# A change to a kernel

A Trainium2 kernel in Tile. Each change is traced through the code before it is run; then its result is given, and at the end why.

## The inputs

From the reference program:

~~~python
D_MODEL = 1024
BATCH = 1
SEQ = 512
DEPTH = 2
D_MIX = D_MODEL
M_WIDTH = D_MIX // 2
M_HEADDIM = 64
M_HEADS = M_WIDTH // M_HEADDIM
M_GROUPS = 2
M_HPG = M_HEADS // M_GROUPS
M_STATE = 128
M_CONV = 4
M_CHUNK = 128
M_CONV_DIM = M_WIDTH + 2 * M_GROUPS * M_STATE
M_PROJ = M_WIDTH + M_CONV_DIM + M_HEADS
S_WIDTH = D_MIX // 4
S_GROUP_CH = 16
S_GROUPS = S_WIDTH // S_GROUP_CH
S_STATE = 64
R_WIDTH = D_MIX - M_WIDTH - S_WIDTH
R_HEADDIM = 64
R_HEADS = R_WIDTH // R_HEADDIM
R_DECAY_LORA = 32
R_AAA_LORA = 32
R_GATE_LORA = 64
R_PROJ = 3 * R_WIDTH + R_DECAY_LORA + R_AAA_LORA + R_GATE_LORA
D_IN = M_PROJ + S_WIDTH + R_PROJ
D_FF = 2816
NORM_EPS = 1e-5
RWKV_GN_EPS = 64e-5
MACARON_WEIGHT = 0.5
kernel_name = 'hybrid_ssd_s5_rwkv7_macaron'
_first_inputs = setup_inputs
_narrow_inputs = setup_inputs
~~~

The reference program's inputs, by name, type and shape:

~~~text
x: float32 [1, 512, 1024]
ffn1_norm: float32 [2, 1024]
ffn1_wg: float32 [2, 1024, 2816]
ffn1_wu: float32 [2, 1024, 2816]
ffn1_wd: float32 [2, 2816, 1024]
mix_norm: float32 [2, 1024]
w_in: float32 [2, 1024, 2696]
w_out: float32 [2, 1024, 1024]
m_A_log: float32 [2, 8]
m_dt_bias: float32 [2, 8]
m_conv_w: float32 [2, 1024, 4]
m_conv_b: float32 [2, 1024]
m_D: float32 [2, 8]
m_norm_w: float32 [2, 512]
s_A_re: float32 [2, 16, 64]
s_A_im: float32 [2, 16, 64]
s_B_re: float32 [2, 16, 64, 16]
s_B_im: float32 [2, 16, 64, 16]
s_C_re: float32 [2, 16, 16, 64]
s_C_im: float32 [2, 16, 16, 64]
s_log_dt: float32 [2, 16]
s_D: float32 [2, 256]
s_glu_w: float32 [2, 256, 256]
s_glu_b: float32 [2, 256]
r_mu: float32 [2, 896]
r_w0: float32 [2, 256]
r_w2: float32 [2, 32, 256]
r_a0: float32 [2, 256]
r_a2: float32 [2, 32, 256]
r_g2: float32 [2, 64, 256]
r_k_k: float32 [2, 256]
r_k_a: float32 [2, 256]
r_r_k: float32 [2, 4, 64]
r_gn_w: float32 [2, 256]
r_gn_b: float32 [2, 256]
ffn2_norm: float32 [2, 1024]
ffn2_wg: float32 [2, 1024, 2816]
ffn2_wu: float32 [2, 1024, 2816]
ffn2_wd: float32 [2, 2816, 1024]
final_norm: float32 [1024]
~~~

## The kernel

This version passes the check below. Parts that the changes do not touch are left out, as marked.

~~~python
from contextlib import ExitStack
import numpy as np
import concourse.bass as bass
import concourse.tile as tile
from concourse import mybir
F32 = mybir.dt.float32
F32R = mybir.dt.float32r
I32 = mybir.dt.int32
AF = mybir.ActivationFunctionType
ALU = mybir.AluOpType
ADD, SUB, MUL, MAX, MIN = ALU.add, ALU.subtract, ALU.mult, ALU.max, ALU.min
PSUM = bass.MemoryType.PSUM
DRAM = bass.MemoryType.DRAM
L = 512
D = 1024
KD = D // 128
FF = 2816
KF = FF // 128
PARTS = ((0, 4), (4, 4), (8, 4), (12, 4), (16, 3), (19, 3))
EPS = 1e-5
EM = 0.6065306597126334
TAGS = {
    "x": (1024, 4), "hh": (512, 8), "hl": (512, 8),
    "raw": (1024, 3), "whi": (1024, 3), "wlo": (1024, 3),
    "rstd": (512, 1), "gain": (32, 2),
    "up": (515, 2), "tm": (512, 1), "kk": (512, 1), "sq": (512, 1), "y": (512, 1), "w": (512, 1),
    "sg": (512, 1), "g": (1024, 1), "p": (1056, 3), "kr": (512, 1), "bon": (1024, 1), "yf": (1024, 1),
    "bk": (2048, 1), "qr": (2048, 1), "bh": (2048, 1), "QG": (2048, 1), "ES": (2048, 1),
    "b0": (1024, 1), "b1": (1024, 1), "b2": (1024, 1), "b3": (1024, 1), "b4": (1024, 1), "b5": (1024, 1),
    "b6": (1024, 1),
}
BANKS = {"mm": 3, "mr": 2, "mc": 1, "ms": 2}
CB = {}
PB = {}
def constants():
# ... lines 36 to 39 left out
    parts = [
        ("ident", p == f),
        ("tri", p <= f),
        ("low", p > f),
# ... lines 44 to 62 left out
def pack(parts, where):
    o = 0
    for n, a in parts:
        where[n] = (o, a.shape[1])
        o += a.shape[1]
    return np.concatenate([a for _, a in parts], 1)
def layout(z):
    n = z["w_in"].shape[0]
    col = lambda v: v.reshape(-1, 128).T
    rep = lambda v: np.tile(v.reshape(1, -1), (128, 1))
# ... lines 73 to 108 left out
    def tiles(w):
        k, m = w.shape[1:]
        return w.reshape(n, k // 128, 128, m // 128, 128).transpose(0, 3, 2, 1, 4)
# ... lines 112 to 127 left out
class Kernel:
    def __init__(self, tc, a, out):
        self.tc, self.nc, self.a, self.out = tc, tc.nc, a, out
    def t(self, tag, shape, dt=F32):
        n, bufs = TAGS[tag]
        v = self.sb.tile([128, n], dt, tag=tag, name=tag, bufs=bufs)
        f = 1
        for s in shape[1:]:
            f *= s
        assert f <= n, (tag, shape)
        v = v[0:shape[0], 0:f]
        if len(shape) == 3:
            v = v.rearrange("p (a b) -> p a b", b=shape[2])
        elif len(shape) == 4:
            v = v.rearrange("p (a b c) -> p a b c", b=shape[2], c=shape[3])
        return v
    def x_tiles(self):
        return [q for _ in range(KD // 2) for q in (lambda x: (x[:, 0], x[:, 1]))(self.t("x", [128, 2, L]))]
    def small(self, name, shape, dt=F32):
        return self.sb.tile(list(shape), dt, tag=name, name=name, bufs=1)
    def bank(self, tag, *shape):
        v = self.ps.tile([128, 512], F32, tag=tag, name=tag, bufs=BANKS[tag])
        if not shape:
            return v
        f = 1
        for s in shape:
            f *= s
        v = v[:, 0:f]
        if len(shape) == 2:
            return v.rearrange("p (a b) -> p a b", b=shape[1])
        if len(shape) == 3:
            return v.rearrange("p (a b c) -> p a b c", b=shape[1], c=shape[2])
        return v
    def k(self, n):
        o, w = CB[n]
        return self.cst[:, o:o + w]
    def p(self, n, j=None):
        o, w = PB[n]
        return self.P[:, o:o + w] if j is None else self.P[:, o + j:o + j + 1]
    def gn(self, n, j):
        o = PB[n][0]
        return self.gains[:, o + j:o + j + 1]
    def load_w(self, src, k, m):
        nc = self.nc
        raw = self.t("raw", [128, k, m])
        hi = self.t("whi", [128, k, m], F32R)
        lo = self.t("wlo", [128, k, m], F32R)
        nc.sync.dma_start(out=raw, in_=src)
        nc.scalar.activation(out=hi, in_=raw, func=AF.Copy)
        nc.vector.tensor_tensor(out=lo, in0=raw, in1=hi.bitcast(F32), op=SUB)
        return hi, lo
    def gemm(self, ps, w, act, ks=None):
        nc = self.nc
        hi, lo = w
        last = len(act) - 1
        for k in ks or range(len(act)):
            ah, al = act[k]
            nc.tensor.matmul(out=ps, lhsT=hi[:, k], rhs=ah, start=(k == 0), stop=False)
            nc.tensor.matmul(out=ps, lhsT=hi[:, k], rhs=al, start=False, stop=False)
            nc.tensor.matmul(out=ps, lhsT=lo[:, k], rhs=ah, start=False, stop=(k == last))
    def split(self, src, hi, lo):
        self.nc.scalar.activation(out=hi, in_=src, func=AF.Copy)
        self.nc.vector.tensor_tensor(out=lo, in0=src, in1=hi.bitcast(F32), op=SUB)
    def split_h(self, src):
        hh, hl = self.t("hh", [128, L], F32R), self.t("hl", [128, L], F32R)
        self.split(src, hh, hl)
        return hh, hl
    def rsqrt(self, v, out, a):
# ... lines 196 to 201 left out
        nc.vector.tensor_tensor(out=out, in0=out, in1=a, op=MUL)
    def row_rstd(self, acc, n, out, dg, bank):
        nc = self.nc
        b = self.bank(bank, 4)
        for i in range(4):
            nc.tensor.matmul(out=b[:, i:i + 1], lhsT=acc[:, 128 * i:128 * i + 128], rhs=self.k("ones")[:, 0:1],
                             start=True, stop=True)
        v, y, a = (self.small(f"rr{bank}{q}", [128, 4]) for q in "vya")
        nc.vector.tensor_scalar(out=v, in0=b, scalar1=1.0 / n, scalar2=EPS, op0=MUL, op1=ADD)
        nc.scalar.activation(out=y, in_=v, func=AF.Ln)
        nc.scalar.activation(out=y, in_=y, func=AF.Exp, scale=-0.5)
        nc.vector.tensor_tensor(out=a, in0=y, in1=y, op=MUL)
        nc.vector.tensor_tensor(out=a, in0=a, in1=v, op=MUL)
        nc.vector.tensor_scalar(out=a, in0=a, scalar1=-0.5, scalar2=1.5, op0=MUL, op1=ADD)
        nc.vector.tensor_tensor(out=y, in0=y, in1=a, op=MUL)
        dg = dg.rearrange("p (i t) -> p i t", i=4)
        nc.vector.tensor_tensor(out=dg, in0=self.k("ident").unsqueeze(1).to_broadcast([128, 4, 128]),
                                in1=y.unsqueeze(2).to_broadcast([128, 4, 128]), op=MUL)
        b = self.bank(bank)
        nc.tensor.matmul(out=b, lhsT=self.k("ones"), rhs=dg, start=True, stop=True)
        nc.scalar.activation(out=out, in_=b, func=AF.Copy)
    def sum_squares(self, xs):
        nc = self.nc
        acc = None
        for k, x in enumerate(xs):
            sq = self.t("up", [128, L])
            nc.scalar.activation(out=sq, in_=x, func=AF.Square)
            if acc is not None:
                a2 = self.t("y" if k % 2 else "w", [128, L])
                nc.gpsimd.tensor_tensor(out=a2, in0=acc, in1=sq, op=ADD)
                sq = a2
            acc = sq
        return acc
# ... lines 235 to 241 left out
        acc = self.sum_squares(self.x)
        rstd = self.t("rstd", [128, L])
# ... lines 244 to 248 left out
        act, rstd = self.norm(gain)
        slots = [q for n in ("bk", "qr", "bh") for q in (lambda g: (g[:, 0], g[:, 1]))(self.t(n, [128, 2, 2 * L], F32R))]
        yield
        for k0, nk in PARTS:
# ... lines 253 to 273 left out
    def mix(self, i):
        nc = self.nc
        act, rstd = self.norm("nm")
        self.rstd = rstd
        xd = self.dp.tile([KD, 128, L], F32, tag="xd", name="xd")
        for k in range(KD):
            nc.sync.dma_start(out=xd[k], in_=self.x[k])
        w_in = self.a["w_in"][i]
        def u(j):
            ps = self.bank("mm")
            self.gemm(ps, self.load_w(w_in[j], KD, 128), act)
            return ps
        for ct in range(2):
            self.s5_u(u(ct), ct)
        self.rwkv_pre()
        self.rwkv_l(u(2))
        ps = self.bank("ms")
        wd = self.small("wdt", [128, KD, 8])
        wd2 = self.small("wdt2", [128, KD, 2, 8], F32R)
        nc.sync.dma_start(out=wd, in_=self.a["w_dt"][i])
        nc.scalar.activation(out=wd2[:, :, 0], in_=wd, func=AF.Copy)
        nc.vector.tensor_tensor(out=wd2[:, :, 1], in0=wd, in1=wd2[:, :, 0].bitcast(F32), op=SUB)
        for k, (ah, al) in enumerate(act):
            nc.tensor.matmul(out=ps[0:16], lhsT=wd2[:, k], rhs=ah, start=(k == 0), stop=False)
            nc.tensor.matmul(out=ps[0:16], lhsT=wd2[:, k], rhs=al, start=False, stop=(k == KD - 1))
        self.ssd_dt(ps[0:16])
        self.s5_core()
        for ct in range(2):
            self.rwkv_k(u(3 + 3 * ct), ct)
            self.rwkv_r(u(4 + 3 * ct), ct)
            self.rwkv_v(u(5 + 3 * ct), ct)
        def part(j, post):
            w = self.load_w(w_in[j], KD, 128)
            ps = self.bank("mm")
            for q in range(0, KD, 2):
                self.gemm(ps, w, act, range(q, q + 2))
                yield
            post(ps)
        def fill():
            for g in range(2):
                o = 9 + 6 * g
                for j in range(4):
                    yield from part(o + j, lambda ps: self.ssd_conv(ps, g, j))
                for j in range(2):
                    yield from part(o + 4 + j, lambda ps: self.ssd_z(ps, g, j))
                    if g == 0:
                        for c in (2 * j, 2 * j + 1):
                            self.ssd_chunk(0, c)
                            yield
                if g == 0:
                    self.ssd_gate(0)
        filler = fill()
        for _ in self.rwkv_core():
            for _ in range(3):
                next(filler, None)
        chain = self.rwkv_chain()
        for _ in filler:
            next(chain, None)
        for c in range(4):
            for _ in range(3):
                next(chain, None)
            self.ssd_chunk(1, c)
        for _ in chain:
            pass
        self.ssd_gate(1)
        ys = [None] * KD
        ys[4:6] = [self.split_h(y) for y in self.s5_out()]
        ys[0:4] = [self.split_h(y) for y in self.ssd_gain()]
        y_r = [self.rwkv_out(ct) for ct in range(2)]
        rs = self.ssd_rstd()
        ys[6:8] = [self.split_h(y) for y in y_r]
        self.x = self.x_tiles()
        for m in range(KD):
            nc.sync.dma_start(out=self.x[m], in_=xd[m])
        w_out = self.a["w_out"][i]
        for k0 in (0, 4):
            for m in range(KD):
                w = self.load_w(w_out[m, :, k0:k0 + 4], 4, 128)
                ps = self.bank("mm")
                self.gemm(ps, w, ys[k0:k0 + 4])
                if k0 == 0:
                    t = self.t("kk" if m % 2 else "sq", [128, L])
                    nc.vector.tensor_tensor(out=t, in0=ps, in1=rs, op=MUL)
                    nc.gpsimd.tensor_tensor(out=self.x[m], in0=self.x[m], in1=t, op=ADD)
                else:
                    nc.vector.tensor_tensor(out=self.x[m], in0=ps, in1=self.x[m], op=ADD)
    def rwkv_pre(self):
        nc = self.nc
        self.mu1 = self.small("mu1", [128, 7])
        nc.vector.tensor_scalar(out=self.mu1, in0=self.p("mu"), scalar1=-1.0, scalar2=1.0, op0=MUL, op1=ADD)
        self.ka1 = self.small("ka1", [128, 2])
        nc.vector.tensor_scalar(out=self.ka1, in0=self.p("ka"), scalar1=-1.0, scalar2=1.0, op0=MUL, op1=ADD)
    def shifted(self, ps, j, out):
        nc = self.nc
        up = self.t("up", [128, L + 1])
        tm = self.t("tm", [128, L])
        nc.gpsimd.memset(up[:, 0:1], 0.0)
        nc.vector.tensor_tensor(out=up[:, 1:], in0=ps, in1=self.rstd, op=MUL)
        nc.scalar.activation(out=tm, in_=up[:, 1:], func=AF.Copy, scale=self.mu1[:, j:j + 1])
        nc.vector.scalar_tensor_tensor(out=out, in0=up[:, 0:L], scalar=self.p("mu", j), in1=tm, op0=MUL, op1=ADD)
# ... lines 374 to 389 left out
        for ct in range(2):
# ... lines 391 to 407 left out
    def rwkv_k(self, ps, ct):
        nc = self.nc
        v32 = lambda a: a.rearrange("p (c t) -> p c t", t=32)
        if ct == 0:
            self.bk = self.t("bk", [128, 4, L]).rearrange("p (c q) t -> p c q t", c=2)
            self.qr = self.t("qr", [128, 4, L]).rearrange("p (c q) t -> p c q t", c=2)
            self.bh = self.t("bh", [128, 4, L]).rearrange("p (c q) t -> p c q t", c=2)
        a, Lam, iL = self.ra[:, ct], self.Lam[:, ct], self.iL[:, ct]
        bk, qr, bh = self.bk[:, ct], self.qr[:, ct], self.bh[:, ct]
        k = self.rk = self.t("kr", [128, L])
        self.shifted(ps, ct + 2, k)
        kk, sq, y, w = (self.t(n, [128, L]) for n in ("kk", "sq", "y", "w"))
        nc.scalar.activation(out=kk, in_=k, func=AF.Copy, scale=self.p("kk", ct))
        nc.scalar.activation(out=sq, in_=kk, func=AF.Square)
        b = self.bank("mr")
        nc.tensor.matmul(out=b, lhsT=self.k("blk64"), rhs=sq, start=True, stop=True)
        nc.vector.tensor_scalar(out=sq, in0=b, scalar1=1e-24, scalar2=None, op0=MAX)
        self.rsqrt(sq, y, w)
        nc.vector.tensor_tensor(out=kk, in0=kk, in1=y, op=MUL)
        nc.vector.tensor_scalar(out=w, in0=a, scalar1=self.p("ka", ct), scalar2=self.ka1[:, ct:ct + 1], op0=MUL, op1=ADD)
        nc.vector.tensor_tensor(out=k, in0=k, in1=w, op=MUL)
        nc.vector.tensor_tensor(out=v32(qr[:, 0]), in0=v32(kk), in1=Lam[:, :, 0:32], op=MUL)
        nc.gpsimd.tensor_tensor(out=kk, in0=kk, in1=a, op=MUL)
        nc.vector.tensor_tensor(out=bk[:, 0], in0=kk, in1=iL, op=MUL)
        nc.vector.tensor_tensor(out=bk[:, 1], in0=k, in1=iL, op=MUL)
        for q in range(2):
            nc.gpsimd.tensor_tensor(out=v32(bh[:, q]), in0=v32(bk[:, q]),
                                    in1=self.LC[:, ct].unsqueeze(2).to_broadcast([128, 16, 32]), op=MUL)
    def rwkv_r(self, ps, ct):
        nc = self.nc
        v32 = lambda a: a.rearrange("p (c t) -> p c t", t=32)
        if ct == 0:
            self.bon = self.t("bon", [128, 2, L])
        x = self.t("kk", [128, L])
        self.shifted(ps, ct, x)
        nc.vector.tensor_tensor(out=v32(self.qr[:, ct, 1]), in0=v32(x), in1=self.Lam[:, ct, :, 1:33], op=MUL)
        nc.vector.scalar_tensor_tensor(out=x, in0=x, scalar=self.p("rk", ct), in1=self.rk, op0=MUL, op1=MUL)
        b = self.bank("mr")
        nc.tensor.matmul(out=b, lhsT=self.k("blk64"), rhs=x, start=True, stop=True)
        nc.scalar.activation(out=self.bon[:, ct], in_=b, func=AF.Copy)
    def rwkv_v(self, ps, ct):
        if ct == 0:
            self.rv = self.t("x", [128, 2, L])
        self.shifted(ps, ct + 4, self.rv[:, ct])
        self.nc.gpsimd.tensor_tensor(out=self.bon[:, ct], in0=self.bon[:, ct], in1=self.rv[:, ct], op=MUL)
    def to_tok(self, src, out):
        nc = self.nc
        for n in range(2):
            b = self.bank("mr").rearrange("p (i c d) -> p i c d", i=2, c=2)
            for i in range(2):
                for ct in range(2):
                    o = (2 * n + i) * 128
                    nc.tensor.transpose(b[:, i, ct], src(ct)[:, o:o + 128], self.k("ident"))
            nc.scalar.activation(out=out[:, 2 * n:2 * n + 2], in_=b.rearrange("p i c (h d) -> p i (c h) d", h=2),
                                 func=AF.Copy)
    def rwkv_core(self):
        nc = self.nc
        bk, qr, bh = self.bk, self.qr, self.bh
        blk = [slice(32 * b, 32 * b + 32) for b in range(4)]
        hd = [slice(0, 64), slice(64, 128)]
        i4 = lambda a: a.rearrange("p (i h) d -> p i h d", i=4)
        vt = self.t("p", [128, 16, 64])
        self.to_tok(lambda ct: self.rv[:, ct], i4(vt))
        MB, MK = (self.t("x", [128, 16, 64]).rearrange("p j (s t) -> p j s t", s=2) for _ in range(2))
        mask = self.k("mqr").rearrange("p (s t) -> p s t", s=2).unsqueeze(1).to_broadcast([128, 8, 2, 32])
        for q, M in ((0, MB), (1, MK)):
            bs = [self.bank("mr", 8, 2, 32) for _ in range(2)]
            for i in range(4):
                for ct in range(2):
                    for b in range(4):
                        for hp in range(2):
                            o = 128 * i + 32 * b
                            nc.tensor.matmul(out=bs[hp][blk[b], 2 * i + ct], lhsT=bk[hd[hp], ct, q, o:o + 32],
                                             rhs=qr[hd[hp], ct, :, o:o + 32], start=True, stop=True)
            for hp in range(2):
                nc.vector.tensor_tensor(out=M.rearrange("p (a h) s t -> p a h s t", h=2)[:, :, hp], in0=bs[hp],
                                        in1=mask, op=MUL)
            if q == 0:
                TT, XE = (self.t("x", [128, 32, 32]).rearrange("p (s j) t -> p s j t", s=2) for _ in range(2))
                E = self.t("ES", [128, 64, 32]).rearrange("p (s j) t -> p s j t", s=4)
                T, Tt, X, E1 = TT[:, 0], TT[:, 1], XE[:, 0], XE[:, 1]
                eb = lambda n: self.k(n).unsqueeze(1).to_broadcast([128, 16, 32])
                nc.vector.tensor_tensor(out=E1, in0=MB[:, :, 0], in1=eb("e1"), op=MUL)
                for n, s in enumerate((2, 4, 8, 16)):
                    nc.gpsimd.tensor_tensor(out=E[:, n], in0=MB[:, :, 0], in1=eb(f"e{s}"), op=MUL)
                nc.vector.tensor_tensor(out=Tt, in0=eb("eye32"), in1=E1, op=SUB)
                f = lambda a: a.rearrange("p a t -> p (a t)")
                nc.vector.transpose(out=f(T), in_=f(Tt))
            yield
        def mm(lh, rh):
            b = self.bank("mr", 16, 32)
            for j in range(16):
                for s in blk:
                    nc.tensor.matmul(out=b[s, j], lhsT=lh[s, j], rhs=rh[s, j], start=True, stop=True)
            return b
        QB = self.t("QG", [128, 16, 128]).rearrange("p j (s d) -> p j s d", s=2)
        bt, kt = self.t("p", [128, 16, 64]), self.t("p", [128, 16, 64])
        tok = [lambda: self.to_tok(lambda ct: qr[:, ct, 0], i4(QB[:, :, 0])),
               lambda: self.to_tok(lambda ct: bh[:, ct, 0], i4(bt)),
               lambda: self.to_tok(lambda ct: bh[:, ct, 1], i4(kt))]
        for n in range(4):
            px = mm(E[:, n], T)
            nc.scalar.activation(out=X, in_=px, func=AF.Copy)
            if n < 3:
                tok[n]()
            yield
            if n < 3:
                p0 = mm(Tt, X)
# ... lines 516 to 529 left out
        TQ = self.t("bh", [128, 16, 128]).rearrange("p j (s d) -> p j s d", s=2)
# ... lines 531 to 540 left out
        Pm = self.t("bk", [128, 32, 64]).rearrange("p (c h) d -> p c h d", c=16)
        Gm = self.t("QG", [128, 32, 64]).rearrange("p (c h) d -> p c h d", c=16)
        S = self.t("ES", [128, 32, 64]).rearrange("p (c h) d -> p c h d", c=16)
        by_b = lambda a, b: a.rearrange("p (i b) h d -> p i b h d", b=4)[:, :, b]
        for ct in range(2):
            nc.gpsimd.tensor_tensor(out=Pm[:, :, ct], in0=self.k("eye64").unsqueeze(1).to_broadcast([128, 16, 64]),
                                    in1=self.LC[:, ct].unsqueeze(2).to_broadcast([128, 16, 64]), op=MUL)
        for bb in ((0, 1), (2, 3)):
# ... lines 549 to 557 left out
            for J in range(16):
                o, i, ct = hd[J % 2], J // 4, J // 2 % 2
                for b in bb:
                    nc.tensor.matmul(out=pb[b][o, i, ct], lhsT=kt[blk[b], J], rhs=vt[blk[b], J], start=True, stop=False)
                for b in bb:
                    nc.tensor.matmul(out=pb[b][o, i, ct], lhsT=bt[blk[b], J], rhs=TQ[blk[b], J, 1], start=False, stop=True)
            for b in bb:
                nc.scalar.activation(out=by_b(Gm, b), in_=pb[b], func=AF.Copy)
            yield
        Y1 = XE.rearrange("p s j t -> p (s j t)").rearrange("p (c t) -> p c t", c=2)
        tb = lambda a, b: a.rearrange("p (i b t) -> p i b t", b=4, t=32)[:, :, b]
        for bb in ((0, 1), (2, 3)):
            pb = {b: self.bank("mr").rearrange("p (s c i t) -> p s c i t", s=2, c=2, i=4) for b in bb}
            for J in range(16):
# ... lines 572 to 575 left out
                for b in bb:
                    nc.tensor.matmul(out=pb[b][o, 0, ct, i], lhsT=vt[blk[b], J], rhs=MK[blk[b], J, 1],
                                     start=True, stop=False)
                for b in bb:
                    nc.tensor.matmul(out=pb[b][o, 0, ct, i], lhsT=TQ[blk[b], J, 1], rhs=MB[blk[b], J, 1],
                                     start=False, stop=True)
            for b in bb:
                for ct in range(2):
                    r = tb(qr[:, ct, 1], b)
                    nc.vector.tensor_tensor(out=r, in0=pb[b][:, 1, ct], in1=r, op=ADD)
                    nc.scalar.activation(out=tb(Y1[:, ct], b), in_=pb[b][:, 0, ct], func=AF.Copy)
            yield
        self.Pm, self.Gm, self.rS, self.Y1 = Pm, Gm, S, Y1
    def rwkv_chain(self):
        nc = self.nc
        S, Pm, Gm = self.rS, self.Pm, self.Gm
        nc.gpsimd.tensor_copy(out=S[:, 1], in_=Gm[:, 0])
        for c in range(1, 15):
            if c % 4 == 1:
                pc = self.bank("mc", 4, 2, 64)
            q = pc[:, (c - 1) % 4]
            for ct in range(2):
                for o in (slice(0, 64), slice(64, 128)):
                    nc.tensor.matmul(out=q[o, ct], lhsT=Pm[o, c, ct], rhs=S[o, c, ct], start=True, stop=True)
            nc.vector.tensor_tensor(out=S[:, c + 1], in0=q, in1=Gm[:, c], op=ADD)
            yield
    def rwkv_out(self, ct):
        nc = self.nc
        S, YQ, y = self.rS, self.qr[:, ct, 1], self.Y1[:, ct]
        b = self.bank("mr")
        for c in range(1, 16):
            for o in (slice(0, 64), slice(64, 128)):
                nc.tensor.matmul(out=b[o, 32 * c:32 * c + 32], lhsT=S[o, c, ct], rhs=YQ[o, 32 * c:32 * c + 32],
                                 start=True, stop=True)
        nc.vector.tensor_tensor(out=y[:, 32:], in0=b[:, 32:], in1=y[:, 32:], op=ADD)
        b = self.bank("mr")
        nc.tensor.matmul(out=b, lhsT=self.k("blk64"), rhs=y, start=True, stop=True)
        nc.vector.scalar_tensor_tensor(out=y, in0=b, scalar=-1.0 / 64, in1=y, op0=MUL, op1=ADD)
        sq, rs, w = (self.t(n, [128, L]) for n in ("sq", "y", "w"))
        nc.scalar.activation(out=sq, in_=y, func=AF.Square)
        b = self.bank("mr")
        nc.tensor.matmul(out=b, lhsT=self.k("blk64"), rhs=sq, start=True, stop=True)
        nc.vector.tensor_scalar(out=sq, in0=b, scalar1=1.0 / 64, scalar2=64e-5, op0=MUL, op1=ADD)
        self.rsqrt(sq, rs, w)
        nc.vector.tensor_tensor(out=y, in0=y, in1=rs, op=MUL)
        nc.vector.scalar_tensor_tensor(out=y, in0=y, scalar=self.p("gw", ct), in1=self.bon[:, ct], op0=MUL, op1=ADD)
        nc.vector.scalar_tensor_tensor(out=y, in0=y, scalar=self.p("gb", ct), in1=self.rg[:, ct], op0=ADD, op1=MUL)
        return y
    def ssd_dt(self, ps):
        nc = self.nc
        d16 = self.t("w", [16, L])
        nc.vector.tensor_tensor(out=d16, in0=ps, in1=self.rstd[0:16], op=MUL)
        b = self.bank("ms", 4, 8)
        for c in range(4):
            nc.tensor.matmul(out=b[:, c], lhsT=d16[:, 128 * c:128 * c + 128], rhs=self.k("sel")[0:16],
                             start=True, stop=True)
        s3 = [128, 4, 8]
        x, e, w, dt, dA = (self.small("dt" + n, s3) for n in "xewda")
        V = nc.vector
        V.tensor_tensor(out=x, in0=b, in1=self.p("db").unsqueeze(1).to_broadcast(s3), op=ADD)
        V.tensor_scalar(out=w, in0=x, scalar1=-1.0, scalar2=None, op0=MUL)
        V.tensor_tensor(out=w, in0=x, in1=w, op=MIN)
        nc.scalar.activation(out=e, in_=w, func=AF.Exp)
        V.tensor_scalar(out=w, in0=e, scalar1=2.0, scalar2=None, op0=ADD)
        V.reciprocal(out=w, in_=w)
        V.tensor_tensor(out=e, in0=e, in1=w, op=MUL)
        V.tensor_tensor(out=w, in0=e, in1=e, op=MUL)
        f = lambda a: a.rearrange("p c h -> p (c h)")
        V.tensor_scalar(out=dt, in0=w, scalar1=2.0 / 19, scalar2=None, op0=MUL)
        for n in (17, 15, 13, 11, 9, 7, 5, 3):
            V.scalar_tensor_tensor(out=f(dt), in0=f(dt), scalar=2.0 / n, in1=f(w), op0=ADD, op1=MUL)
        V.scalar_tensor_tensor(out=f(dt), in0=f(dt), scalar=2.0, in1=f(e), op0=ADD, op1=MUL)
        V.scalar_tensor_tensor(out=f(dt), in0=f(x), scalar=0.0, in1=f(dt), op0=MAX, op1=ADD)
        ea = self.small("ea", [128, 8])
        nc.scalar.activation(out=ea, in_=self.p("al"), func=AF.Exp)
        V.scalar_tensor_tensor(out=dA, in0=dt, scalar=-1.0, in1=ea.unsqueeze(1).to_broadcast(s3), op0=MUL, op1=MUL)
        b = self.bank("ms", 3, 32)
        for n, m in enumerate(("tri", "low", "ones")):
            nc.tensor.matmul(out=b[:, n], lhsT=self.k(m), rhs=f(dA), start=True, stop=True)
        ex = self.small("ex", [128, 3, 4, 8])
        nc.scalar.activation(out=ex.rearrange("p n c h -> p n (c h)"), in_=b, func=AF.Exp)
        self.dt, self.dA, self.eA, self.dec, self.cdec = dt, dA, ex[:, 0], ex[:, 1], ex[:, 2]
    def ssd_conv(self, ps, g, j):
        nc = self.nc
        if j == 0:
            self.xs = self.t(f"b{g}", [128, 2, L])
            self.BC = self.t("b2", [128, 2, L])
        ch = (2 * g, 2 * g + 1, 4 + g, 6 + g)[j]
        x = self.xs[:, j] if j < 2 else self.BC[:, j - 2]
        up = self.t("up", [128, L + 3])
        nc.gpsimd.memset(up[:, 0:3], 0.0)
        nc.vector.tensor_tensor(out=up[:, 3:], in0=ps, in1=self.rstd, op=MUL)
        o = PB["cw"][0] + 4 * ch
        w = [self.P[:, o + q:o + q + 1] for q in range(4)]
        nc.scalar.activation(out=x, in_=up[:, 0:L], func=AF.Identity, scale=w[0], bias=self.p("cb", ch))
        for q in range(1, 4):
            nc.vector.scalar_tensor_tensor(out=x, in0=up[:, q:q + L], scalar=w[q], in1=x, op0=MUL, op1=ADD)
        nc.scalar.activation(out=x, in_=x, func=AF.Silu)
    def ssd_chunk(self, g, c):
        nc = self.nc
        s4, s2 = [128, 4, 128], [128, 4, 64]
        H = slice(4 * g, 4 * g + 4)
        tk = slice(128 * c, 128 * c + 128)
        if c == 0:
            self.ED = self.t("b3", [128, 2, 4, 128])
            self.rz = self.t("b4", [128, 2, L])
            self.XX = self.t("b5", [128, 4, 4, 64])
            self.B6 = self.t("b6", [128, 8, 128])
            self.S = self.rz[:, 1].rearrange("p (q h d) -> p q h d", q=2, h=4)
        q = c % 2
        ED, rt = self.ED[:, q], self.rz[:, 0].rearrange("p (h t) -> p h t", h=4)
        X, Xd = self.XX[:, q], self.XX[:, 2 + q]
        Bt, cb = self.B6[:, q], self.B6[:, 2 + q]
        yo = self.B6[:, 4 + 2 * q:6 + 2 * q].rearrange("p a (h d) -> p (a h) d", h=2)
        B, C = self.BC[:, 0], self.BC[:, 1]
        nc.gpsimd.tensor_tensor(out=rt, in0=self.k("tri").unsqueeze(1).to_broadcast(s4),
                                in1=self.dA[:, c, H].unsqueeze(2).to_broadcast(s4), op=MUL)
        b = self.bank("ms", 4, 128)
        nc.tensor.matmul(out=b, lhsT=self.k("low"), rhs=rt, start=True, stop=True)
        nc.scalar.activation(out=ED, in_=b, func=AF.Exp)
        b = self.bank("ms", 4, 128)
        for j in range(2):
            nc.tensor.transpose(b[:, j], self.xs[:, j, tk], self.k("ident"))
        nc.tensor.transpose(b[:, 2], B[:, tk], self.k("ident"))
        nc.tensor.matmul(out=b[:, 3], lhsT=B[:, tk], rhs=C[:, tk], start=True, stop=True)
        nc.vector.tensor_tensor(out=X, in0=b[:, 0:2].rearrange("p j (h d) -> p (j h) d", h=2),
                                in1=self.dt[:, c, H].unsqueeze(2).to_broadcast(s2), op=MUL)
        nc.vector.tensor_tensor(out=cb, in0=b[:, 3], in1=self.k("tri"), op=MUL)
        nc.vector.tensor_tensor(out=ED, in0=ED, in1=cb.unsqueeze(1).to_broadcast(s4), op=MUL)
        if c < 3:
            nc.scalar.activation(out=Bt, in_=b[:, 2], func=AF.Copy)
            nc.gpsimd.tensor_tensor(out=Xd, in0=X, in1=self.dec[:, c, H].unsqueeze(2).to_broadcast(s2), op=MUL)
        b = self.bank("ms", 2, 4, 64)
        if c:
            nc.tensor.matmul(out=b[:, 1], lhsT=C[:, tk], rhs=self.S[:, q], start=True, stop=True)
            nc.vector.tensor_tensor(out=yo, in0=b[:, 1], in1=self.eA[:, c, H].unsqueeze(2).to_broadcast(s2), op=MUL)
        if c < 3:
            nc.tensor.matmul(out=b[:, 0], lhsT=Bt, rhs=Xd, start=True, stop=True)
            Sn = self.S[:, 1 - q]
            if c == 0:
                nc.vector.tensor_copy(out=Sn, in_=b[:, 0])
            else:
                nc.gpsimd.tensor_tensor(out=Sn, in0=self.S[:, q],
                                        in1=self.cdec[:, c, H].unsqueeze(2).to_broadcast(s2), op=MUL)
                nc.vector.tensor_tensor(out=Sn, in0=b[:, 0], in1=Sn, op=ADD)
        b = self.bank("ms", 2, 128)
        for j in range(2):
            for hp in range(2):
                nc.tensor.matmul(out=b[64 * hp:64 * hp + 64, j], lhsT=X[:, 2 * j + hp], rhs=ED[:, 2 * j + hp],
                                 start=True, stop=(c == 0), skip_group_check=True)
            if c:
                nc.tensor.matmul(out=b[:, j], lhsT=yo[:, 2 * j:2 * j + 2], rhs=self.k("ident"),
                                 start=False, stop=True, skip_group_check=True)
        for j in range(2):
            x = self.xs[:, j, tk]
            nc.vector.scalar_tensor_tensor(out=x, in0=x, scalar=self.p("D", 2 * g + j), in1=b[:, j], op0=MUL, op1=ADD)
    def ssd_z(self, ps, g, j):
        nc = self.nc
        if j == 0:
            self.zz = [None, None]
        z = self.zz[j] = self.t("kr" if j else "sg", [128, L])
        nc.vector.tensor_tensor(out=z, in0=ps, in1=self.rstd, op=MUL)
        nc.scalar.activation(out=z, in_=z, func=AF.Silu)
    def ssd_gate(self, g):
        if g == 0:
            self.ym = []
        for j in range(2):
            y = self.xs[:, j]
            self.nc.vector.tensor_tensor(out=y, in0=y, in1=self.zz[j], op=MUL)
            self.ym.append(y)
    def ssd_gain(self):
        nc = self.nc
        self.macc = self.sum_squares(self.ym)
        for j, y in enumerate(self.ym):
            nc.vector.tensor_scalar(out=y, in0=y, scalar1=self.p("nw", j), scalar2=None, op0=MUL)
        return self.ym
    def ssd_rstd(self):
        rs = self.t("rstd", [128, L])
        self.row_rstd(self.macc, 512, rs, self.t("tm", [128, L]), "ms")
        return rs
    def exp_exact(self, x, out, k, r, q, ki):
        V = self.nc.vector
        V.tensor_scalar(out=k, in0=x, scalar1=1.4426950408889634, scalar2=None, op0=MUL)
        V.tensor_scalar(out=k, in0=k, scalar1=12582912.0, scalar2=None, op0=ADD)
        V.tensor_scalar(out=k, in0=k, scalar1=-12582912.0, scalar2=None, op0=ADD)
        V.scalar_tensor_tensor(out=r, in0=k, scalar=-0.693359375, in1=x, op0=MUL, op1=ADD)
        V.scalar_tensor_tensor(out=r, in0=k, scalar=2.12194440e-4, in1=r, op0=MUL, op1=ADD)
        V.tensor_scalar(out=q, in0=r, scalar1=1.0 / 5040, scalar2=None, op0=MUL)
        for f in (720, 120, 24, 6, 2, 1):
            V.scalar_tensor_tensor(out=q, in0=q, scalar=1.0 / f, in1=r, op0=ADD, op1=MUL)
        V.tensor_scalar(out=k, in0=k, scalar1=127.0, scalar2=0.0, op0=ADD, op1=MAX)
        V.tensor_scalar(out=ki, in0=k, scalar1=255.0, scalar2=8388608.0, op0=MIN, op1=MUL)
        V.scalar_tensor_tensor(out=out, in0=q, scalar=1.0, in1=ki.bitcast(F32), op0=ADD, op1=MUL)
    def s5_tables(self, i):
        nc = self.nc
        V, G = nc.vector, nc.gpsimd
# ... lines 772 to 775 left out
        def t():
            o = nxt[0]
            nxt[0] += 16
            return sm[:, o:o + 16]
        pw = (lambda a: (a[:, 0], a[:, 1]))(self.t("g", [128, 2, L]))
        v9 = lambda j: pw[j // 3][:, 144 * (j % 3):144 * (j % 3) + 144].rearrange("p (d g) -> p d g", g=16)
        PR, PI, SR, SI, NI, NR = (v9(j) for j in range(6))
        up = self.small("s5r", [128, 2, 8, 16])
        RR, RI = up[:, 0], up[:, 1]
# ... lines 785 to 864 left out
                def axpy(o, a, x, b, y):
                    G.tensor_tensor(out=o, in0=x, in1=cb(a), op=MUL)
                    G.tensor_tensor(out=b1, in0=y, in1=cb(b), op=MUL)
                    G.tensor_tensor(out=o, in0=o, in1=b1, op=ADD)
# ... lines 869 to 888 left out
                    nc.tensor.transpose(b[:, j], W[:, j].rearrange("p t h -> p (t h)"), self.k("ident"))
# ... lines 890 to 909 left out
        def square():
            cmul(co, si, co, si, c2, s2, w, w2)
            G.tensor_copy(out=co, in_=c2)
            G.tensor_copy(out=si, in_=s2)
            unit()
        unit()
        for _ in range(3):
# ... lines 917 to 929 left out
        G.tensor_copy(out=dT[:, :, 1:], in_=mag.unsqueeze(2).to_broadcast([128, 16, 63]))
        self.s5 = halves, cT, sT, dT
    def s5_u(self, ps, ct):
        nc = self.nc
        if ct == 0:
            self.ud = self.dp.tile([256, 8, 64], F32, tag="ud", name="ud")
            self.u8, self.s5z = (lambda a: (a[:, 0:16], a[:, 16:32]))(self.t("bh", [128, 32, 64]))
            self.us = self.t("x", [128, 16, 64])
        us = self.us[:, 8 * ct:8 * ct + 8]
        nc.vector.tensor_tensor(out=us.rearrange("p t c -> p c t"), in0=ps.rearrange("p (c t) -> p c t", t=8),
                                in1=self.rstd.rearrange("p (c t) -> p c t", t=8), op=MUL)
        nc.sync.dma_start(out=self.ud[128 * ct:128 * ct + 128], in_=us)
        for j in range(8):
            nc.sync.dma_start(out=self.u8[16 * j:16 * j + 16, 8 * ct:8 * ct + 8],
                              in_=self.ud[128 * ct:128 * ct + 128, j].rearrange("(g h) c -> h g c", h=16))
    def s5_core(self):
        nc = self.nc
        halves, cT, sT, dT = self.s5
        u8 = self.u8
        z = self.s5z
        z2, A1 = (lambda a: (a[:, 0:16], a[:, 16:32]))(self.t("bk", [128, 32, 64]))
        f = lambda a: a.rearrange("p g c -> p (g c)")
        for h in range(2):
            Et = halves[h][0]
            bp, bq = self.bank("ms", 8, 64), self.bank("mc", 8, 64)
            for j in range(8):
                u = u8[:, 8 * h + j]
                nc.tensor.matmul(out=bp[:, j], lhsT=Et[:, j], rhs=u, start=True, stop=True)
                nc.tensor.matmul(out=bq[0:64, j], lhsT=Et[:, j, 64:128], rhs=u, start=True, stop=True)
                nc.tensor.matmul(out=bq[64:128, j], lhsT=Et[:, j, 0:64], rhs=u, start=True, stop=True)
            g = slice(8 * h, 8 * h + 8)
            nc.vector.tensor_tensor(out=z[:, g], in0=bp, in1=cT[:, g], op=MUL)
            nc.vector.scalar_tensor_tensor(out=f(z2[:, g]), in0=f(bq), scalar=self.k("sgn"), in1=f(sT[:, g]),
                                           op0=MUL, op1=MUL)
        nc.vector.tensor_tensor(out=z, in0=z, in1=z2, op=ADD)
        nc.vector.tensor_tensor_scan(out=f(z2), data0=f(dT), data1=f(z), initial=0.0, op0=MUL, op1=ADD)
        nc.gpsimd.memset(A1[:, :, 0:1], 0.0)
        nc.gpsimd.memset(z[:, :, 0:1], 0.0)
        nc.vector.tensor_tensor(out=A1[:, :, 1:], in0=z2[:, :, 0:63], in1=cT[:, :, 0:63], op=MUL)
        nc.vector.tensor_tensor(out=z[:, :, 1:], in0=z2[:, :, 0:63], in1=sT[:, :, 0:63], op=MUL)
        yd = self.dp.tile([16, 16, 8, 64], F32, tag="yd", name="yd")
        y8 = u8
        for h in range(2):
            _, Kt, L1, L2 = halves[h]
            b = self.bank("ms", 8, 64)
            for j in range(8):
                g = 8 * h + j
                nc.tensor.matmul(out=b[:, j], lhsT=Kt[:, j], rhs=u8[:, g], start=True, stop=False)
                nc.tensor.matmul(out=b[:, j], lhsT=L1[:, j], rhs=A1[:, g], start=False, stop=False)
                nc.tensor.matmul(out=b[:, j], lhsT=L2[:, j], rhs=z[:, g], start=False, stop=True)
            nc.scalar.activation(out=y8[:, 8 * h:8 * h + 8], in_=b, func=AF.Gelu_apprx_tanh)
        for j in range(8):
            nc.sync.dma_start(out=yd[:, :, j].rearrange("g h c -> h g c"), in_=y8[16 * j:16 * j + 16])
        self.yf = (lambda a: (a[:, 0], a[:, 1]))(self.t("yf", [128, 2, L]))
        for ct in range(2):
            nc.sync.dma_start(out=self.yf[ct], in_=yd[8 * ct:8 * ct + 8].rearrange("g h t c -> (g h) (t c)"))
    def s5_out(self):
        nc = self.nc
        o = PB["glu"][0]
        bs = []
        for m in range(2):
            b = self.bank("ms")
            for k in range(2):
                q = o + 256 * k + 128 * m
                nc.tensor.matmul(out=b, lhsT=self.P[:, q:q + 128], rhs=self.yf[k], start=(k == 0), stop=(k == 1))
            bs.append(b)
        ys = []
        for m in range(2):
            sg, y = self.t("up", [128, L]), self.t("sq" if m else "w", [128, L])
            nc.scalar.activation(out=sg, in_=bs[m], func=AF.Sigmoid, bias=self.p("gl", m))
            nc.vector.tensor_tensor(out=y.rearrange("p (c t) -> p t c", t=8),
                                    in0=self.yf[m].rearrange("p (t c) -> p t c", t=8),
                                    in1=sg.rearrange("p (t c) -> p t c", t=8), op=MUL)
            ys.append(y)
        return ys
    def consts(self):
        self.cst = self.small("cst", list(self.a["cst"].shape))
        self.nc.sync.dma_start(out=self.cst, in_=self.a["cst"])
    def layer_params(self, i):
        self.gains = self.t("gain", [128, 32])
        self.nc.sync.dma_start(out=self.gains, in_=self.a["gains"][i])
    def layer_params2(self, i):
        self.P = self.sb.tile([128, self.a["par"].shape[2]], F32, tag="par", name="par", bufs=1)
        self.nc.sync.dma_start(out=self.P, in_=self.a["par"][i])
    def run(self):
        nc = self.nc
        with ExitStack() as es:
            self.sb = es.enter_context(self.tc.tile_pool(name="sb", bufs=1))
            self.ps = es.enter_context(self.tc.tile_pool(name="ps", bufs=1, space=PSUM))
            self.dp = es.enter_context(self.tc.tile_pool(name="dp", bufs=1, space=DRAM))
# ... lines 1020 to 1046 left out
def kernel(**inputs):
# ... lines 1048 to 1051 left out
    aps = {k: nc.dram_tensor(f"in_{k}", v.shape, mybir.dt.from_np(v.dtype), kind="ExternalInput").ap()
           for k, v in arrays.items()}
    out = nc.dram_tensor("out_0", (KD, 128, L), F32, kind="ExternalOutput").ap()
# ... lines 1055 to 1060 left out
~~~

## The check

Each version is built for the chip and then run in the instruction-level simulator with its race detector on. The run must end, and the outputs must be finite and agree with the reference within bounds. A version can fail by a data race, a semaphore race, a deadlock, NaN or inf, wrong values, a read of memory that it has not written, or a refusal by the build. The simulator fills memory that was never written with NaN and refuses most reads of bytes that still belong to an earlier tile. Tile gives a tile its slot at its first write; tiles of one tag take their slots in the order in which the code first writes them, while other ready work may be reordered; a deadlock over slots is found when the kernel is built. The race detector takes semaphore waits and drains, with what follows from them, as order. Queue order serves between TensorE's matmuls and transposes, except in the row-tile case below; on another engine it does not order a compute instruction's write after an earlier compute instruction's read, whatever the distance. It also counts as data races, when nothing orders them, two engines on one PSUM bank and 32-partition quadrant, reads included; two matmuls from different row tiles of one tiling mode into one bank and quadrant; and two Pool instructions in which different Q7 cores both read or both write the same 16 partitions, the cores being counted from each operand's start partition. A wait on an engine's compute instruction covers its earlier compute instructions. Most reads of SBUF or PSUM bytes last written under another tensor's name are refused, padding included.

## Change 1, to the kernel above

~~~diff
--- before.py
+++ after.py
@@ -29,6 +29,7 @@
     "b0": (1024, 1), "b1": (1024, 1), "b2": (1024, 1), "b3": (1024, 1), "b4": (1024, 1), "b5": (1024, 1),
     "b6": (1024, 1),
 }
+UNITS = {"core": [4] * 12 + [3] * 4, "chain": [2] * 4}
 BANKS = {"mm": 3, "mr": 2, "mc": 1, "ms": 2}
 CB = {}
 PB = {}
@@ -283,6 +284,7 @@
             ps = self.bank("mm")
             self.gemm(ps, self.load_w(w_in[j], KD, 128), act)
             return ps
+        self.rv = self.t("x", [128, 2, L])
         for ct in range(2):
             self.s5_u(u(ct), ct)
         self.rwkv_pre()
@@ -293,15 +295,19 @@
         nc.sync.dma_start(out=wd, in_=self.a["w_dt"][i])
         nc.scalar.activation(out=wd2[:, :, 0], in_=wd, func=AF.Copy)
         nc.vector.tensor_tensor(out=wd2[:, :, 1], in0=wd, in1=wd2[:, :, 0].bitcast(F32), op=SUB)
-        for k, (ah, al) in enumerate(act):
-            nc.tensor.matmul(out=ps[0:16], lhsT=wd2[:, k], rhs=ah, start=(k == 0), stop=False)
-            nc.tensor.matmul(out=ps[0:16], lhsT=wd2[:, k], rhs=al, start=False, stop=(k == KD - 1))
-        self.ssd_dt(ps[0:16])
-        self.s5_core()
+        s5 = self.s5_core()
         for ct in range(2):
             self.rwkv_k(u(3 + 3 * ct), ct)
+            if ct == 0:
+                next(s5)
+                for k, (ah, al) in enumerate(act):
+                    nc.tensor.matmul(out=ps[0:16], lhsT=wd2[:, k], rhs=ah, start=(k == 0), stop=False)
+                    nc.tensor.matmul(out=ps[0:16], lhsT=wd2[:, k], rhs=al, start=False, stop=(k == KD - 1))
+                self.ssd_dt(ps[0:16])
             self.rwkv_r(u(4 + 3 * ct), ct)
             self.rwkv_v(u(5 + 3 * ct), ct)
+            if ct == 0:
+                next(s5, None)
         def part(j, post):
             w = self.load_w(w_in[j], KD, 128)
             ps = self.bank("mm")
@@ -309,54 +315,72 @@
                 self.gemm(ps, w, act, range(q, q + 2))
                 yield
             post(ps)
+        ys = [None] * KD
+        xs = []
+        w_out = self.a["w_out"][i]
+        def project(k0, nk, m):
+            if k0 == 0 and m % 2 == 0:
+                x = self.t("x", [128, 2, L])
+                for j in range(2):
+                    xs.append(x[:, j])
+                    nc.sync.dma_start(out=x[:, j], in_=xd[m + j])
+            w = self.load_w(w_out[m, :, k0:k0 + nk], nk, 128)
+            ps = self.bank("mm")
+            for q in range(0, nk, 2):
+                self.gemm(ps, w, ys[k0:k0 + nk], range(q, q + 2))
+                yield
+            nc.vector.tensor_tensor(out=xs[m], in0=ps, in1=xs[m], op=ADD)
         def fill():
-            for g in range(2):
-                o = 9 + 6 * g
-                for j in range(4):
-                    yield from part(o + j, lambda ps: self.ssd_conv(ps, g, j))
-                for j in range(2):
-                    yield from part(o + 4 + j, lambda ps: self.ssd_z(ps, g, j))
-                    if g == 0:
-                        for c in (2 * j, 2 * j + 1):
-                            self.ssd_chunk(0, c)
-                            yield
-                if g == 0:
-                    self.ssd_gate(0)
+            conv = lambda g, j: part(9 + 6 * g + j, lambda ps: self.ssd_conv(ps, g, j))
+            gate = lambda g, j: part(13 + 6 * g + j, lambda ps: self.ssd_z(ps, g, j))
+            for j in range(4):
+                yield from conv(0, j)
+            for j in range(2):
+                yield from gate(0, j)
+                self.ssd_chunk(0, j)
+                yield
+            for j in range(2):
+                yield from conv(1, j)
+                self.ssd_chunk(0, 2 + j)
+                yield
+            self.ssd_gate(0)
+            for j in range(2, 4):
+                yield from conv(1, j)
+            for j in range(2):
+                yield from gate(1, j)
+                self.ssd_chunk(1, j)
+                yield
+            for j in range(2, 4):
+                self.ssd_chunk(1, j)
+                yield
+            self.ssd_gate(1)
+            ys[4:6] = [self.split_h(y) for y in self.s5_out()]
+            yield
+            ys[0:4] = [self.split_h(y) for y in self.ssd_norm()]
+            for m in range(KD):
+                yield from project(0, 6, m)
         filler = fill()
-        for _ in self.rwkv_core():
-            for _ in range(3):
+        def some(n):
+            for _ in range(n):
                 next(filler, None)
+        core = self.rwkv_core()
+        for n in UNITS["core"]:
+            next(core)
+            some(n)
         chain = self.rwkv_chain()
+        for n in UNITS["chain"]:
+            next(core, None)
+            next(chain, None)
+            some(n)
+        for _ in chain:
+            some(1)
         for _ in filler:
-            next(chain, None)
-        for c in range(4):
-            for _ in range(3):
-                next(chain, None)
-            self.ssd_chunk(1, c)
-        for _ in chain:
             pass
-        self.ssd_gate(1)
-        ys = [None] * KD
-        ys[4:6] = [self.split_h(y) for y in self.s5_out()]
-        ys[0:4] = [self.split_h(y) for y in self.ssd_gain()]
-        y_r = [self.rwkv_out(ct) for ct in range(2)]
-        rs = self.ssd_rstd()
-        ys[6:8] = [self.split_h(y) for y in y_r]
-        self.x = self.x_tiles()
+        ys[6:8] = [self.split_h(self.rwkv_out(ct)) for ct in range(2)]
         for m in range(KD):
-            nc.sync.dma_start(out=self.x[m], in_=xd[m])
-        w_out = self.a["w_out"][i]
-        for k0 in (0, 4):
-            for m in range(KD):
-                w = self.load_w(w_out[m, :, k0:k0 + 4], 4, 128)
-                ps = self.bank("mm")
-                self.gemm(ps, w, ys[k0:k0 + 4])
-                if k0 == 0:
-                    t = self.t("kk" if m % 2 else "sq", [128, L])
-                    nc.vector.tensor_tensor(out=t, in0=ps, in1=rs, op=MUL)
-                    nc.gpsimd.tensor_tensor(out=self.x[m], in0=self.x[m], in1=t, op=ADD)
-                else:
-                    nc.vector.tensor_tensor(out=self.x[m], in0=ps, in1=self.x[m], op=ADD)
+            for _ in project(6, 2, m):
+                pass
+        self.x = xs
     def rwkv_pre(self):
         nc = self.nc
         self.mu1 = self.small("mu1", [128, 7])
@@ -446,8 +470,6 @@
         nc.tensor.matmul(out=b, lhsT=self.k("blk64"), rhs=x, start=True, stop=True)
         nc.scalar.activation(out=self.bon[:, ct], in_=b, func=AF.Copy)
     def rwkv_v(self, ps, ct):
-        if ct == 0:
-            self.rv = self.t("x", [128, 2, L])
         self.shifted(ps, ct + 4, self.rv[:, ct])
         self.nc.gpsimd.tensor_tensor(out=self.bon[:, ct], in0=self.bon[:, ct], in1=self.rv[:, ct], op=MUL)
     def to_tok(self, src, out):
@@ -466,8 +488,9 @@
         blk = [slice(32 * b, 32 * b + 32) for b in range(4)]
         hd = [slice(0, 64), slice(64, 128)]
         i4 = lambda a: a.rearrange("p (i h) d -> p i h d", i=4)
-        vt = self.t("p", [128, 16, 64])
+        bt, vt, kt = (self.t("p", [128, 16, 64]) for _ in range(3))
         self.to_tok(lambda ct: self.rv[:, ct], i4(vt))
+        TT, XE = (self.t("x", [128, 32, 32]).rearrange("p (s j) t -> p s j t", s=2) for _ in range(2))
         MB, MK = (self.t("x", [128, 16, 64]).rearrange("p j (s t) -> p j s t", s=2) for _ in range(2))
         mask = self.k("mqr").rearrange("p (s t) -> p s t", s=2).unsqueeze(1).to_broadcast([128, 8, 2, 32])
         for q, M in ((0, MB), (1, MK)):
@@ -483,7 +506,6 @@
                 nc.vector.tensor_tensor(out=M.rearrange("p (a h) s t -> p a h s t", h=2)[:, :, hp], in0=bs[hp],
                                         in1=mask, op=MUL)
             if q == 0:
-                TT, XE = (self.t("x", [128, 32, 32]).rearrange("p (s j) t -> p s j t", s=2) for _ in range(2))
                 E = self.t("ES", [128, 64, 32]).rearrange("p (s j) t -> p s j t", s=4)
                 T, Tt, X, E1 = TT[:, 0], TT[:, 1], XE[:, 0], XE[:, 1]
                 eb = lambda n: self.k(n).unsqueeze(1).to_broadcast([128, 16, 32])
@@ -501,7 +523,6 @@
                     nc.tensor.matmul(out=b[s, j], lhsT=lh[s, j], rhs=rh[s, j], start=True, stop=True)
             return b
         QB = self.t("QG", [128, 16, 128]).rearrange("p j (s d) -> p j s d", s=2)
-        bt, kt = self.t("p", [128, 16, 64]), self.t("p", [128, 16, 64])
         tok = [lambda: self.to_tok(lambda ct: qr[:, ct, 0], i4(QB[:, :, 0])),
                lambda: self.to_tok(lambda ct: bh[:, ct, 0], i4(bt)),
                lambda: self.to_tok(lambda ct: bh[:, ct, 1], i4(kt))]
@@ -564,7 +585,8 @@
             for b in bb:
                 nc.scalar.activation(out=by_b(Gm, b), in_=pb[b], func=AF.Copy)
             yield
-        Y1 = XE.rearrange("p s j t -> p (s j t)").rearrange("p (c t) -> p c t", c=2)
+        self.Pm, self.Gm, self.rS = Pm, Gm, S
+        Y1 = self.Y1 = self.t("p", [128, 2, L])
         tb = lambda a, b: a.rearrange("p (i b t) -> p i b t", b=4, t=32)[:, :, b]
         for bb in ((0, 1), (2, 3)):
             pb = {b: self.bank("mr").rearrange("p (s c i t) -> p s c i t", s=2, c=2, i=4) for b in bb}
@@ -585,7 +607,6 @@
                     nc.vector.tensor_tensor(out=r, in0=pb[b][:, 1, ct], in1=r, op=ADD)
                     nc.scalar.activation(out=tb(Y1[:, ct], b), in_=pb[b][:, 0, ct], func=AF.Copy)
             yield
-        self.Pm, self.Gm, self.rS, self.Y1 = Pm, Gm, S, Y1
     def rwkv_chain(self):
         nc = self.nc
         S, Pm, Gm = self.rS, self.Pm, self.Gm
@@ -743,16 +764,14 @@
             y = self.xs[:, j]
             self.nc.vector.tensor_tensor(out=y, in0=y, in1=self.zz[j], op=MUL)
             self.ym.append(y)
-    def ssd_gain(self):
-        nc = self.nc
-        self.macc = self.sum_squares(self.ym)
+    def ssd_norm(self):
+        nc = self.nc
+        acc = self.sum_squares(self.ym)
+        rs = self.t("rstd", [128, L])
+        self.row_rstd(acc, 512, rs, self.t("tm", [128, L]), "ms")
         for j, y in enumerate(self.ym):
-            nc.vector.tensor_scalar(out=y, in0=y, scalar1=self.p("nw", j), scalar2=None, op0=MUL)
+            nc.vector.scalar_tensor_tensor(out=y, in0=y, scalar=self.p("nw", j), in1=rs, op0=MUL, op1=MUL)
         return self.ym
-    def ssd_rstd(self):
-        rs = self.t("rstd", [128, L])
-        self.row_rstd(self.macc, 512, rs, self.t("tm", [128, L]), "ms")
-        return rs
     def exp_exact(self, x, out, k, r, q, ki):
         V = self.nc.vector
         V.tensor_scalar(out=k, in0=x, scalar1=1.4426950408889634, scalar2=None, op0=MUL)
@@ -933,8 +952,8 @@
         nc = self.nc
         if ct == 0:
             self.ud = self.dp.tile([256, 8, 64], F32, tag="ud", name="ud")
-            self.u8, self.s5z = (lambda a: (a[:, 0:16], a[:, 16:32]))(self.t("bh", [128, 32, 64]))
-            self.us = self.t("x", [128, 16, 64])
+            self.u8 = self.t("x", [128, 16, 64])
+            self.us = self.t("bon", [128, 16, 64])
         us = self.us[:, 8 * ct:8 * ct + 8]
         nc.vector.tensor_tensor(out=us.rearrange("p t c -> p c t"), in0=ps.rearrange("p (c t) -> p c t", t=8),
                                 in1=self.rstd.rearrange("p (c t) -> p c t", t=8), op=MUL)
@@ -946,8 +965,8 @@
         nc = self.nc
         halves, cT, sT, dT = self.s5
         u8 = self.u8
-        z = self.s5z
-        z2, A1 = (lambda a: (a[:, 0:16], a[:, 16:32]))(self.t("bk", [128, 32, 64]))
+        z, z2 = self.t("x", [128, 16, 64]), self.t("x", [128, 16, 64])
+        A1 = self.t("yf", [128, 16, 64])
         f = lambda a: a.rearrange("p g c -> p (g c)")
         for h in range(2):
             Et = halves[h][0]
@@ -967,6 +986,7 @@
         nc.gpsimd.memset(z[:, :, 0:1], 0.0)
         nc.vector.tensor_tensor(out=A1[:, :, 1:], in0=z2[:, :, 0:63], in1=cT[:, :, 0:63], op=MUL)
         nc.vector.tensor_tensor(out=z[:, :, 1:], in0=z2[:, :, 0:63], in1=sT[:, :, 0:63], op=MUL)
+        yield
         yd = self.dp.tile([16, 16, 8, 64], F32, tag="yd", name="yd")
         y8 = u8
         for h in range(2):
~~~

### Trace

1. Hunks in order.
- `UNITS` is added: core `[4] * 12 + [3] * 4`, chain `[2] * 4`.
- `self.rv` is requested from tag "x" at the top of `mix`.
- `s5_core` becomes a generator. Its first half runs after `rwkv_k(.., 0)`, its second after `rwkv_v(.., 0)`. The w_dt matmuls and `ssd_dt` move between them ("ms" bank, tag "w").
- `project` is new: tag "x", raw/whi/wlo, "mm" banks, DRAM xd.
- `fill` is reordered: conv(0,*), gate(0,j)+chunk(0,j), conv(1,j)+chunk(0,2+j), `ssd_gate(0)`, conv(1,2..3), gate(1,j)+chunk(1,j), chunk(1,2..3), `ssd_gate(1)`, the s5 output, the norm, then projections.
- The drivers become `core`, `chain` and `some`. The old projection loop goes.
- bt, vt, kt are requested together from "p". TT and XE are requested earlier from "x". Y1 moves from XE to "p".
- Pm, Gm and rS are published before the Y1 part.
- `ssd_gain` and `ssd_rstd` merge into `ssd_norm`.
- u8 moves to "x", us to "bon", z and z2 to "x", A1 to "yf".

2. "x" slots (4). First writes run u8 (DMA in `s5_u`), z and z2 (first half of `s5_core`), rv (`shifted` in `rwkv_v`). That makes four tiles on four slots. The earlier request of rv does not matter, since a slot is given at the first write. Then MB, XE (through E1), TT (through Tt) and MK take over as u8, z, z2 and rv are released. rv's last readers are `to_tok` and the bon product, both before MB's writes in the code. No cycle appears here.

3. "bon" and "yf", one buffer each. us is read by the DMA into `ud` before `self.bon` is first written in `rwkv_r`. A1 is read by the `L1` matmuls before the DMA into the new yf tile. Sizes are 16*64 = 1024 against 1024 for both tags. The releases precede the new first writes in the code, so these close.

4. The dt matmuls. `ps = self.bank("ms")` is requested early but first written after the two bp banks. Each bp is read by the z product and freed, so two buffers suffice. The group has start at k = 0 and stop at k = KD-1 = 7. This closes.

5. Is `act` still held when `split_h` needs "hh"/"hl" (8 each)? The last act user is gate(1,1), issued before `s5_out`. The splits then total 2 + 4 + 2 = 8. They fit.

6. `project` arithmetic. project(0, 6, m): load 6*128 = 768 <= 1024; q = 0, 2, 4; `last` = 5, start at k = 0, stop at k = 5. project(6, 2, m): q = 0 only, start at k = 0, stop at k = 1. The add reads one PSUM operand and one SBUF operand, which is legal for VectorE. `xs` collects 8 views over four tiles, made at m = 0, 2, 4, 6.

7. Unit count. conv(0,*) is 16 yields; gate(0,*) with chunk is 10, giving 26; conv(1,0..1) with chunk gives 36; conv(1,2..3) gives 44; gate(1,*) with chunk gives 54; two chunks give 56; s5_out gives 57. Projections start at unit 58. The core phase spends 48 + 12 = 60 units. Hence the first project tile of "x" comes after the 16th `next(core)`, the second at unit 64 and the third at unit 70. Whether `rwkv_core` has at least 16 yields depends on left-out lines 516 to 540, and no finding rests on that.

8. The reordered `fill`, on the state that SSD methods share. `ssd_conv` holds:
`if j == 0: self.xs = self.t(f"b{g}", [128, 2, L])` and `self.BC = self.t("b2", [128, 2, L])`.
`ssd_chunk(g, c)` takes no tile argument. It reads `B, C = self.BC[:, 0], self.BC[:, 1]` and `self.xs[:, j, tk]`. The argument g selects only `H` and the D column. No hunk alters either method's binding of these names.

9. By hand, for the group 0 trips. conv(0,0) binds xs to the b0 tile and BC to the first b2 tile. conv(0,1) writes xs[:, 1]; conv(0,2) and conv(0,3) write BC[:, 0] and BC[:, 1]. chunk(0,0) and chunk(0,1) therefore read written bytes.

10. The next loop: `for j in range(2): yield from conv(1, j); self.ssd_chunk(0, 2 + j)`. At j = 0, conv(1,0) runs `post(ps)` after its four yields, that is `ssd_conv(ps, 1, 0)`. It rebinds `self.xs` to a new b1 tile and `self.BC` to a new b2 tile. Only `xs[:, 0]` gets written, since `x = self.xs[:, j] if j < 2 else self.BC[:, j - 2]`.
Then ssd_chunk(0, 2) has tk = 256:384 and runs:
- `nc.tensor.transpose(b[:, j], self.xs[:, j, tk], ...)`, whose j = 1 reads the unwritten half of b1;
- `nc.tensor.transpose(b[:, 2], B[:, tk], ...)`, which reads the new b2 tile, in which nothing has been written;
- `matmul(out=b[:, 3], lhsT=B[:, tk], rhs=C[:, tk], ...)`, the same.

11. Could a line close this? The writers of the new BC are conv(1,2) and conv(1,3), in the loop `for j in range(2, 4): yield from conv(1, j)`, after both remaining group 0 chunks and after `ssd_gate(0)`. Tile derives order from code order, so a later write does not feed an earlier read. Could a saved alias protect it? The block at `c == 0` saves ED, rz, XX, B6 and S, but neither xs nor BC. The old fill ran all four group 0 chunks and `ssd_gate(0)` before conv(1,0), and that protection is gone. Nothing closes it.

12. Consequences further on. chunk(0,3) again reads the unwritten BC tile. `ssd_gate(0)` takes `self.xs[:, j]` of b1 rather than b0, so group 0's output would be wrong as well, and `ym` would hold b1's halves twice. These lie behind the unwritten read.

13. `ssd_norm`: rs goes to "rstd" after `self.rstd`'s last use in gate(1,1). The fused STT has a [P,1] scalar and two SBUF inputs starting at partition 0. `Y1` in "p" waits for one of bt, vt, kt or an earlier p tile. Part of that region is left out, and the printed part shows no earlier failure.

14. Weighing. The read of the new BC tile before any write is certain on every schedule, since it is fixed by code order. The wrong values of `ssd_gate(0)` come after it. The new b2 tile has no slot at that read because its first write is later, so the refusal should take the form of a read of unwritten memory, whether the build or the simulator voices it. A deadlock or NaN report is a lesser alternative. The forecast is a failure by reading memory never written, first in `ssd_chunk(0, 2)`.

Verdict before the run: it reads memory that it has not written, or goes out of bounds (chance of passing: 3 in 100).

### Result

The version read memory that it had not written, or went out of bounds.

~~~text
RuntimeError: Attempt to read data for sbuf tensor b2_4862 (id: 584) accessed memory that's potentially conflicting with
  - b2_4075 (line 134, 
~~~

## Trying a fix

Step 10 found this fault: b2_4862 is the BC tile rebound by conv(1, 0), and b2_4075 likely group 0's, cut after line 134. Group 0's chunks and gate need xs kept per group, and BC rebound only at its first write, j == 2.

~~~diff
--- before.py
+++ after.py
@@ -680,8 +680,11 @@
         nc = self.nc
         if j == 0:
-            self.xs = self.t(f"b{g}", [128, 2, L])
+            if g == 0:
+                self.xs = [None, None]
+            self.xs[g] = self.t(f"b{g}", [128, 2, L])
+        if j == 2:
             self.BC = self.t("b2", [128, 2, L])
         ch = (2 * g, 2 * g + 1, 4 + g, 6 + g)[j]
-        x = self.xs[:, j] if j < 2 else self.BC[:, j - 2]
+        x = self.xs[g][:, j] if j < 2 else self.BC[:, j - 2]
         up = self.t("up", [128, L + 3])
         nc.gpsimd.memset(up[:, 0:3], 0.0)
@@ -717,5 +720,5 @@
         b = self.bank("ms", 4, 128)
         for j in range(2):
-            nc.tensor.transpose(b[:, j], self.xs[:, j, tk], self.k("ident"))
+            nc.tensor.transpose(b[:, j], self.xs[g][:, j, tk], self.k("ident"))
         nc.tensor.transpose(b[:, 2], B[:, tk], self.k("ident"))
         nc.tensor.matmul(out=b[:, 3], lhsT=B[:, tk], rhs=C[:, tk], start=True, stop=True)
@@ -749,5 +752,5 @@
                                  start=False, stop=True, skip_group_check=True)
         for j in range(2):
-            x = self.xs[:, j, tk]
+            x = self.xs[g][:, j, tk]
             nc.vector.scalar_tensor_tensor(out=x, in0=x, scalar=self.p("D", 2 * g + j), in1=b[:, j], op0=MUL, op1=ADD)
     def ssd_z(self, ps, g, j):
@@ -762,5 +765,5 @@
             self.ym = []
         for j in range(2):
-            y = self.xs[:, j]
+            y = self.xs[g][:, j]
             self.nc.vector.tensor_tensor(out=y, in0=y, in1=self.zz[j], op=MUL)
             self.ym.append(y)
~~~

Chunks (0, 2) and (0, 3) and `ssd_gate(0)` now read b0 and the first b2 tile. conv(1, 2) writes the second b2 tile after those readers in code order, so its one buffer suffices. No tile is added; b0 merely lives until the norm's splits. A second fault among the interleaved core, chain and projections could have been hidden, but the printed slots and banks show none. A pass is likely. Chance of passing: 83 in 100.

The patched version passed the check.

The pass confirms that the rebinding was the fault; the patched version was not run on a chip. The patch cures it and gives up no part of the change: the order of `fill` stays. Saving `xs` and `BC` at `c == 0` in `ssd_chunk`, where ED and rz are bound, would serve the chunks too, but `ssd_gate` would then have to read the saved `xs` as well.

## Why change 1 failed

The deciding rule, that most reads of bytes still belonging to an earlier tile are refused, comes from the check, and the message shows such a refusal; that the name is rebound comes from the code. The passing kernel was protected because all four group 0 chunks and `ssd_gate(0)` preceded conv(1,0).

A chip would be harmed too. By the code, chunks 2 and 3 of group 0 would transpose group 1's b1 tile and `ssd_gate(0)` would gate it, giving wrong values (not run).

The trace in hindsight. Steps 8 to 11 decided it. Step 14 is false in one detail: it expected "a read of unwritten memory" by a tile without a slot, while the message reports bytes that potentially conflict with another tile. The pass of the patched version also settles, for the check, step 7's doubt over the yields of `rwkv_core` and step 13's over `Y1`, both of which rested partly on left-out lines.

To carry over. When a change interleaves the stages of two groups, follow each `self.` name that a stage rebinds and check that every remaining consumer of the earlier group runs before the rebinding or reaches its own tile another way, by group or by a saved reference.
